# A change to a kernel

A Trainium2 kernel in Tile. Each change is traced through the code before it is run; then its result is given, and at the end why.

## The inputs

From the reference program:

~~~python
D_MODEL = 1024
BATCH = 1
SEQ = 512
DEPTH = 2
N_A_LAYERS = DEPTH // 2
N_B_LAYERS = DEPTH - N_A_LAYERS
HEAD_DIM = 64
MIX_WIDTH = D_MODEL
MEM_HEADS = 4
MEM_WIDTH = MEM_HEADS * HEAD_DIM
N_MEM = 256
LRU_WIDTH = MIX_WIDTH - MEM_WIDTH
LRU_BLOCKS = 6
LRU_BLOCK = LRU_WIDTH // LRU_BLOCKS
CONV_WIDTH = 4
LRU_C = 8.0
SWA_Q_HEADS = (MIX_WIDTH - MEM_WIDTH) // HEAD_DIM
SWA_KV_HEADS = 4
SWA_GROUP = SWA_Q_HEADS // SWA_KV_HEADS
KV_WIDTH = SWA_KV_HEADS * HEAD_DIM
WINDOW = 128
BLOCK = 128
ROPE_DIM = HEAD_DIM // 4
ROPE_THETA = 500000.0
D_FF = -(-8 * D_MODEL // (3 * 256)) * 256
A_IN_WIDTH = 2 * LRU_WIDTH + MEM_WIDTH
B_IN_WIDTH = SWA_Q_HEADS * HEAD_DIM + MEM_WIDTH
EPS = 1e-6
NEG_INF = -1e30
DEPTH_2 = 1
GRID_W = 64
CTX_LEN = 256
D_MIX = D_MODEL
D_MLSTM = D_MIX // 2
MLSTM_HEADS = 4
MLSTM_DH = D_MLSTM // MLSTM_HEADS
QKV_BLOCK = 4
N_QKV_BLOCKS = D_MLSTM // QKV_BLOCK
CONV_K = 3
CHUNK = 128
D_FOURIER = D_MIX - D_MLSTM
FOURIER_GROUPS = 4
N_EXPERT_GROUPS = 4
def setup_inputs(seed=0):
    out = dict(first_inputs(seed))
    for name, value in second_inputs(seed + 1).items():
        if name != "x":
            out[name + "_2"] = value
    return out
def setup_inputs(seed=0):
    import zlib
    import numpy as np
    out = dict(_drawn_inputs(seed))
    spreads = {}
    factors = {'b_gate_r': 4.741,
     'b_gate_i': 3.34,
     'sinks': 3.397,
     'ctx_2': 2.859,
     'b_ada_2': 3.359,
     'g_pre_mix_2': 3.141,
     'g_post_mix_2': 3.848,
     'g_post_ffn_2': 8.0,
     'conv_b_2': 4.97,
     'mlstm_norm_w_2': 7.524,
     'mlstm_skip_2': 8.0,
     'b_router_group_2': 4.276,
     'b_router_expert_2': 8.0}
    for name, (base, spread) in spreads.items():
        noise = np.random.default_rng([zlib.crc32(name.encode()), seed]).standard_normal(out[name].shape)
        drawn = base * np.exp(spread * noise) if base else spread * noise
        out[name] = jnp.asarray(drawn.astype(out[name].dtype))
    for name, factor in factors.items():
        out[name] = (out[name] * factor).astype(out[name].dtype)
    return out
~~~

## The kernel

This version passes the check below. Parts that the changes do not touch are left out, as marked.

~~~python
import math
from contextlib import nullcontext
import numpy as np
import concourse.bass as bass
import concourse.tile as tile
from concourse import mybir
F32 = mybir.dt.float32
F32R = mybir.dt.float32r
I32 = mybir.dt.int32
AF = mybir.ActivationFunctionType
ALU = mybir.AluOpType
AX = mybir.AxisListType
PSUM = bass.MemoryType.PSUM
DRAM = bass.MemoryType.DRAM
P = 128
T = 512
D = 1024
NM = 256
# ... lines 19 to 24 stand in the diff
def _cols(v):
    return np.ascontiguousarray(v.reshape(-1, P).T)
def _feat(x):
    n = x.shape[0]
    return np.ascontiguousarray(x.T.reshape(-1, P, n).transpose(1, 0, 2))
def _wchunks(w, width=256):
    k, m = w.shape
# ... lines 32 to 41 left out
FREE = NE - FIXED
ORDER_F = [0, 1, 2, 3, 4, 5]
ORDER_B = [1, 0, 5, 4, 3, 2]
def _pack(parts, table):
    at = 0
    out = []
    for name, a in parts:
        table[name] = (at, a.shape[1])
        at += a.shape[1]
        out.append(a)
    return np.ascontiguousarray(np.concatenate(out, 1))
def _consts():
# ... lines 54 to 73 left out
    first = np.where(c < P, NEG, mask).astype(f)
    return [("ident", np.eye(P, dtype=f))], [("perm", perm), ("ropec", C), ("ropes", S)], np.concatenate([first, mask], 1)
def _consts2():
# ... lines 77 to 81 left out
    ct, st = np.cos(a), -np.sin(a)
    st[0] = 1 - 2 * (n % 2)
    ft = np.concatenate([ct, st]).reshape(4, P, T).transpose(1, 0, 2).reshape(P, 4 * T)
# ... lines 85 to 87 left out
    posm, grp, grpt, eye = np.zeros((P, 6)), np.zeros((P, 8)), np.zeros((P, 64)), np.zeros((P, 8))
    for d, order in enumerate((ORDER_F, ORDER_B)):
        for j, ch in enumerate(order):
            for h in range(4):
                r = 32 * d + 4 * ch + h
                posm[r, j] = grp[r, 4 * d + h] = grpt[4 * d + h, r] = 1
    eye[:8] = np.eye(8)
    return ([("ft", ft.astype(f))],
            [("mf", np.where(s <= t, 0.0, NEG).astype(f)), ("mb", np.where(s >= t, 0.0, NEG).astype(f)),
             ("posm", posm.astype(f)), ("grp", grp.astype(f)), ("grpt", grpt.astype(f)), ("eye", eye.astype(f))],
# ... lines 98 to 133 left out
def prep(i):
# ... lines 135 to 141 left out
    parts += [("mem_norm", _cols(i["mem_norm"])), ("norm_kv", _cols(i["norm_kv"]))]
# ... lines 143 to 153 left out
    for d, n in enumerate(("b_if_fwd_2", "b_if_bwd_2")):
# ... lines 155 to 168 left out
    a["w_kv"] = _wchunks(i["w_kv_shared"])
    wb = i["w_in_b"][0]
    a["w_in_b"] = _wchunks(np.concatenate([wb[:, :768][:, Q_PERM], wb[:, 768:]], 1))
    for l in range(2):
# ... lines 173 to 179 left out
        a[f"w_fi{l}"] = np.ascontiguousarray(np.stack([g, u], 3).transpose(2, 1, 0, 3, 4).reshape(22, P, 8, 256))
        wf = i["w_ffn_out"][l].reshape(22, P, 4, 256)
        for p, (s, n) in enumerate(FFN_PARTS):
            a[f"w_fo{l}_{p}"] = np.ascontiguousarray(wf[s:s + n].transpose(2, 1, 0, 3))
# ... lines 184 to 211 left out
class Chunks:
    def __init__(self, tiles):
        self.t, self.n = tiles, tiles[0].shape[1]
# ... lines 215 to 217 left out
class Kern:
    def __init__(self, tc, I, O, tap=None):
        self.tc, self.nc, self.I, self.O = tc, tc.nc, I, O
# ... lines 221 to 225 left out
    def v(self, name):
        s, n = VEC[name]
        return self.vec[:, s:s + n]
    def c(self, name):
        if name in CST:
            s, n = CST[name]
            return self.cst[:, s:s + n]
        s, n = CS1[name]
        return self.cst1[:, s:s + n]
    def X1(self, dt=F32):
        return Chunks([self.px.tile([P, 2, T], dt, name="X1", bufs=4) for _ in range(4)])
    def split(self, hi, lo, src, scale=None):
        nc = self.nc
        if scale is None:
            ins = nc.scalar.copy(hi, src)
            nc.vector.tensor_sub(lo, src, hi.bitcast(F32))
            return ins
        else:
            nc.scalar.activation(hi, src, AF.Copy, scale=scale)
            nc.vector.scalar_tensor_tensor(lo, src, scale, hi.bitcast(F32), op0=ALU.mult, op1=ALU.subtract)
    def mm3(self, ps, wh, wl, xh, xl, start, stop):
        mm = self.nc.tensor.matmul
        mm(ps, lhsT=wh, rhs=xh, start=start, stop=False)
        mm(ps, lhsT=wh, rhs=xl, start=False, stop=False)
        mm(ps, lhsT=wl, rhs=xh, start=False, stop=stop)
    def wload(self, src, K, gain=None):
# ... lines 252 to 254 left out
        for k0 in range(0, K, 4):
            n = min(4, K - k0)
            hi = self.pw.tile([P, 4, 256], F32R, name="whi", bufs=self.wbufs)
            lo = self.pw.tile([P, 4, 256], F32R, name="wlo", bufs=self.wbufs)
            if raw is None:
                raw = self.pwr.tile([P, K, 256], F32, name="wraw", bufs=self.rawb)
                nc.sync.dma_start(raw, src)
            if gain is None:
                for k in range(0, n, 2):
                    k1 = min(n, k + 2)
                    self.split(hi[:, k:k1], lo[:, k:k1], raw[:, k0 + k:k0 + k1])
            else:
                for k in range(n):
                    self.split(hi[:, k], lo[:, k], raw[:, k0 + k], gain[:, k0 + k:k0 + k + 1])
# ... lines 269 to 286 stand in the diff
                ps.append(self.pps.tile([P, T], F32, name="mm", bufs=self.mmb))
            for k in ks:
# ... lines 289 to 300 stand in the diff
        nc.vector.tensor_scalar(x, x, 1.0 / dim, EPS, op0=ALU.mult, op1=ALU.add)
        nc.vector.reciprocal(y, s)
        nc.vector.tensor_mul(a, y, y)
        nc.vector.scalar_tensor_tensor(a, a, -0.5, x, op0=ALU.mult, op1=ALU.mult)
        nc.vector.scalar_tensor_tensor(y, a, 1.5, y, op0=ALU.add, op1=ALU.mult)
        return root
    def rstd_row(self, accs, N, out=None, dim=D):
        nc = self.nc
        nt = N // P
        ps = self.pps.tile([P, T], F32, name="ax", bufs=2)
        na = len(accs)
        for n, acc in enumerate(accs):
            for j in range(nt):
                nc.tensor.matmul(ps[:, j * na + n:j * na + n + 1], lhsT=acc[:, j * P:(j + 1) * P],
                                 rhs=self.ones[:, 0:1], start=True, stop=True)
        y = self.pt.tile([P, 4, 4], F32, name="rs_y", bufs=self.ab)
        x, s, r, a = (y[:, j, :nt] for j in range(4))
        nc.vector.reduce_sum(x, ps[:, :nt * na].rearrange("p (j n) -> p j n", n=na), axis=AX.X)
        self.rsqrt(r, x, s, a, dim)
        dg = self.tmp().rearrange("p (a b) -> p a b", b=P)
        nc.vector.tensor_mul(dg[:, :nt], self.c("ident")[:, None, :].to_broadcast([P, nt, P]),
                             r[:, :, None].to_broadcast([P, nt, P]))
        ps2 = self.pps.tile([P, T], F32, name="ax", bufs=2)
        nc.tensor.matmul(ps2[:, :N], lhsT=self.ones, rhs=dg[:, :nt].rearrange("p a b -> p (a b)"), start=True, stop=True)
        if out is None:
            return ps2[:, :N]
        nc.scalar.copy(out, ps2[:, :N])
    def tmp(self, n=T):
        t = self.pt.tile([P, T], F32, name=self.tag, bufs=self.tb)
        return t[:, :n]
    def sq_acc(self, accs, src, c, n=8, out=None):
        nc = self.nc
        w = src.shape[-1]
        if c == 0:
            accs.append(out[0] if out else self.pt.tile([P, T], F32, name="acc", bufs=self.ab)[:, :w])
            nc.scalar.activation(accs[0], src, AF.Square)
        elif c < n - 2:
            s = self.tmp(w)
            nc.scalar.activation(s, src, AF.Square)
            nc.gpsimd.tensor_add(accs[0], accs[0], s)
        else:
            accs.append(out[c - n + 3] if out else self.pt.tile([P, T], F32, name="sq2", bufs=2)[:, :w])
            nc.scalar.activation(accs[-1], src, AF.Square)
# ... lines 344 to 379 stand in the diff
        def each():
            groups[0] += 1
            if last and beside and steps:
                steps.pop()
                next(beside)
            if groups[0] * 13 // 33 > (groups[0] - 1) * 13 // 33 and (self.ada_next < 12 * (l + 1) or self.ada_rest):
                self.ada_step()
        for p, (s, n) in enumerate(FFN_PARTS):
# ... lines 388 to 418 stand in the diff
        mt = self.X1()
        for j in range(4):
            nc.sync.dma_start(mt.t[j][:, :, :NM], self.I["memT"][:, 2 * j:2 * j + 2])
        mh = self.p1.tile([P, 8, NM], F32R, name="ah")
        ml = self.p1.tile([P, 8, NM], F32R, name="al")
        acc = []
        for c in range(8):
            self.split(mh[:, c], ml[:, c], mt[:, c, :NM], self.v("mem_norm")[:, c:c + 1])
            self.sq_acc(acc, mt[:, c, :NM], c)
        rr = self.row_tile(NM)
        self.rstd_row(acc, NM, rr)
        self.mk, self.mv = [], []
        for l in range(2):
            mk = self.p1.tile([P, 2, NM], F32, name=f"mk{l}")
# ... lines 433 to 439 stand in the diff
                t = self.tmp(NM)
                nc.vector.tensor_mul(t, ps, rr)
                pt = self.pps.tile([P, T], F32, name="ax", bufs=2)
                for b in range(2):
                    nc.tensor.transpose(pt[:, b * P:(b + 1) * P], t[:, b * P:(b + 1) * P], self.c("ident"))
                nc.scalar.copy(mv[:, :, (m - 2) * P:(m - 1) * P], pt[:, :256].rearrange("p (b f) -> p b f", b=2))
            self.dense([self.I[f"w_mem{l}"][j] for j in range(2)], 8, mh, ml, NM, evac)
    def attend(self, q, k, v, yh, yl, y, sink=None):
        nc = self.nc
        st = self.pt.tile([P, 4, 4, 2], F32, name="at_s", bufs=3)
        mx, nm, sm, rc = (st[:, j] for j in range(4))
        pts = []
        for np_ in range(2):
            n2 = slice(2 * np_, 2 * np_ + 2)
            pss = [self.pps.tile([P, 2, 256], F32, name="at", bufs=2) for _ in range(2)]
            if sink is not None:
# ... lines 456 to 458 left out
            for i in range(2):
                n = 2 * np_ + i
                for r in range(2):
                    s = slice(64 * r, 64 * r + 64)
                    keys, o = k(n, s)
                    nc.tensor.matmul(pss[r][:, i, o:], lhsT=q[s, n * P:(n + 1) * P], rhs=keys, start=sink is None,
                                     stop=sink is None or i == 1)
            pT = self.p1.tile([P, 2, 2, 2, P], F32, name="pT", bufs=2)
            pts.append(pT)
            for r in range(2):
                nc.vector.reduce_max(mx[:, n2, r], pss[r], axis=AX.X)
                if sink is None:
# ... lines 471 to 474 left out
                e = self.pt.tile([P, 2, 256], F32, name="tmp", bufs=self.tb)
                px = self.pps.tile([P, 2, 2, P], F32, name="ax", bufs=2)
# ... lines 477 to 484 left out
                else:
                    nc.scalar.copy(pT[:, r], px)
        if sink is not None:
# ... lines 488 to 491 left out
        yb = self.pps.tile([P, 4, 2, 64], F32, name="ax", bufs=2)
        for n in range(4):
            for r in range(2):
                vs = [(b, v(n, b, r)) for b in range(2)]
                vs = [(b, x) for b, x in vs if x is not None]
                for b, x in vs:
                    nc.tensor.matmul(yb[:, n, r], lhsT=pts[n // 2][:, r, n % 2, b], rhs=x, start=b == vs[0][0], stop=b == 1)
        yt = self.pt.tile([P, 4, 2, 64], F32, name="tmp", bufs=self.tb)
        nc.vector.tensor_mul(yt, yb, rc[:, :, :, None].to_broadcast([P, 4, 2, 64]))
        px = self.pps.tile([P, 4, P], F32, name="ax", bufs=2)
        for n in range(4):
            nc.tensor.transpose(px[:, n], yt[:, n].rearrange("p r d -> p (r d)"), self.c("ident"))
        self.split(yh[:, y], yl[:, y], px.rearrange("p n q -> p (n q)"))
    def mem_attn(self, l, mq, yh, yl):
        mk, mv = self.mk[l], self.mv[l]
        for c in range(2):
            self.attend(mq[:, c], lambda n, s: (mk[s, c], 0),
                        lambda n, b, r: mv[:, b, c * P + 64 * r:c * P + 64 * r + 64], yh, yl, 6 + c)
# ... lines 510 to 525 left out
    def layer_a(self, h):
        nc = self.nc
        I = self.I
        xh = self.p1.tile([P, 8, T], F32R, name="xh")
        xl = self.p1.tile([P, 8, T], F32R, name="xl")
        acc = []
        g = self.v("norm_mix_pre0")
        for c in range(8):
            self.split(xh[:, c], xl[:, c], h[:, c], g[:, c:c + 1])
            self.sq_acc(acc, h[:, c], c)
        rr = self.row_tile()
        self.rstd_row(acc, T, rr)
# ... lines 538 to 547 left out
        yh = yl = None
        hs = self.X1()
        sc = self.p1.tile([P, 8, T], F32, name="ah")
        av, vv, zv = {}, {}, {}
        mq = hs.t[3]
        def lru1(c):
            xr = xrs.pop(c)
            y = self.tmp()
# ... lines 556 to 561 left out
            pr = [self.pps.tile([P, T], F32, name="ax", bufs=2) for _ in range(2)]
# ... lines 563 to 567 left out
            r = self.tmp()
# ... lines 569 to 576 left out
        def lru2(c):
            z, v, a = zv[c], vv[c], av[c]
            nc.scalar.activation(z, z, AF.Sqrt)
            nc.vector.memset(z[:, 0:1], 1.0)
            nc.vector.scalar_tensor_tensor(v, v, 0.5, z, op0=ALU.mult, op1=ALU.mult)
# ... lines 582 to 588 stand in the diff
                xrs[m] = t
                lru1(m)
                if m % 3 == 2:
                    for c in range(m - 2, m + 1):
                        lru2(c)
            elif m < 8:
                nc.vector.tensor_mul(mq[:, m - 6], ps, rr)
                if m == 7:
                    st["yh"] = self.p1.tile([P, 8, T], F32R, name="ah")
                    st["yl"] = self.p1.tile([P, 8, T], F32R, name="al")
                    self.mem_attn(0, mq, st["yh"], st["yl"])
            else:
                c = m - 8
                nc.vector.tensor_mul(t, ps, rr)
                nc.scalar.activation(t, t, AF.Gelu_apprx_tanh)
                nc.vector.tensor_mul(t, t, hs[:, c])
                self.split(st["yh"][:, c], st["yl"][:, c], t)
# ... lines 606 to 625 stand in the diff
        I = self.I
        n1 = sum(n for _, n in CS1.values())
        self.cst1 = self.p1.tile([P, n1], F32, name="cst1")
        nc.sync.dma_start(self.cst1, I["cst1"])
        kv = self.p1.tile([P, 4, T], F32, name="kv")
        kT = kv[:, :2]
        vt = kv[:, 2:].rearrange("p a (b c) -> p (a b) c", b=2)
        sk = self.p1.tile([P, 2, 12], F32, name="sk")
        nc.sync.dma_start(sk[:, 0], I["sinks"].to_broadcast([P, 12]))
        nc.vector.tensor_scalar(sk[:, 1], sk[:, 0], -1.0, None, op0=ALU.mult)
        t = self.tmp()
        nc.sync.dma_start(t, I["masks"])
        self.masks = self.p1.tile([P, 2, 256], F32R, name="mk0")
# ... lines 639 to 655 stand in the diff
        def swa(c):
            kc = c // 3
            def keys(n, s):
                return (kT[s, kc, :P], P) if n == 0 else (kT[s, kc, (n - 1) * P:(n + 1) * P], 0)
# ... lines 660 to 666 stand in the diff
                    self.mem_attn(1, qm.t[3], yh, yl)
                return
            t = self.tmp()
            nc.vector.tensor_mul(t, ps, rr)
            self.rope(qm[:, m], t)
            swa(m)
        self.dense([I["w_in_b"][j] for j in range(4)], 8, xh, xl, T, evac_q, gain=self.v("norm_mix_pre1"),
# ... lines 674 to 681 stand in the diff
            nc.sync.dma_start(po, I["pos"][:, 4 * f:4 * f + 4])
            for c in range(4):
                nc.gpsimd.tensor_add(h[:, 4 * f + c], h[:, 4 * f + c], po[:, c])
        context = self.context()
        mix, acc = self.ffn(1, xh, xl, rr, context)
        self.rstd_row(acc, T, acc2)
        for _ in context:
            pass
        return mix
# ... lines 691 to 693 left out
    def ada_start(self):
        nc = self.nc
        self.sc = self.pt.tile([P, 2, 8], F32, name="silc")
        for j, n in enumerate(("c", "c_ctx")):
# ... lines 698 to 700 left out
    def ada_step(self):
# ... lines 702 to 704 left out
        if j < 24:
            self.ada_next += 1
            raw = self.pwr.tile([P, 8, 256], F32, name="wraw", bufs=self.rawb)
            nc.sync.dma_start(raw, self.I["w_ada"][j])
            for w in range(2 if j < 8 else 1):
                t = self.tmp(256)
# ... lines 711 to 717 left out
        for j, w, t in rest:
            ps = self.pps.tile([P, T], F32, name="ax", bufs=2)
# ... lines 720 to 724 left out
            else:
                r, o = divmod((j - 8) * 256, D)
                ro = self.tmp()[0:1].rearrange("o (a b) -> o a b", a=2)
# ... lines 728 to 736 left out
    def conv3(self, out, x, n):
        nc = self.nc
        for c in range(4):
            y = self.tmp(n)
# ... lines 741 to 747 left out
    def gates(self, act, xm, n, c0):
        nc = self.nc
        nt = n // P
        ps = self.pps.tile([P, 2, 2, 8, 4], F32, name="ax", bufs=2)
        for t in range(nt):
            for k in range(8):
                src = (act, xm)[k // 4]
                nc.tensor.matmul(ps[:, :, :, c0 + t], lhsT=src[:, k % 4, t * P:(t + 1) * P], rhs=self.wc[:, k],
                                 start=k == 0, stop=k == 7)
        nc.scalar.copy(self.Gt[:, :, :, c0:c0 + nt], ps[:, :, :, c0:c0 + nt])
    def tokens(self, dst, src, w, bd, n):
        nc = self.nc
        for t in range(n // P):
            ps = self.pps.tile([P, 4, P], F32, name="mm", bufs=self.mmb)
            for c in range(4):
                nc.tensor.matmul(ps[:, c], lhsT=src[:, c, t * P:(t + 1) * P], rhs=bd[:, w, c], start=True, stop=True)
            nc.vector.tensor_copy(dst(t), ps)
    def context(self):
        nc, I, p1 = self.nc, self.I, self.p1
# ... lines 767 to 770 left out
        cx = p1.tile([P, 8, NC], F32, name="xh")
# ... lines 772 to 775 left out
        bt = [p1.tile([P, 2, 4, P], F32, name="pT", bufs=2) for _ in range(2)]
        nc.sync.dma_start(bt[0], I["w_qkvT"][:, 0:2])
        nc.sync.dma_start(bt[1][:, 0], I["w_qkvT"][:, 2])
        x2 = p1.tile([P, 2, 8, NC + 2], F32R, name="xl")
        xh, xl = x2[:, 0], x2[:, 1]
        accs = []
        for w in range(2):
            self.split(xh[:, :, NC + 1 - w], xl[:, :, NC + 1 - w], self.modc[:, w, 0:8])
        for c in range(8):
            self.split(xh[:, c, :NC], xl[:, c, :NC], cx[:, c], self.gs[:, 1, c:c + 1])
            self.sq_acc(accs, cx[:, c], c)
        yield
        ps = self.pps.tile([P, 8, 2, 2, 4], F32, name="ax", bufs=2)
        for c in range(4):
            nc.tensor.matmul(ps[:, c], lhsT=bt[0][:, 0, c], rhs=wif[:, c], start=True, stop=False)
            nc.tensor.matmul(ps[:, c], lhsT=bt[0][:, 1, c], rhs=wif[:, 4 + c], start=False, stop=True)
        for c in range(4):
            nc.tensor.matmul(ps[:, 4 + c], lhsT=bt[1][:, 0, c], rhs=wif[:, 8 + c], start=True, stop=True)
        nc.scalar.copy(self.wc, ps)
# ... lines 795 to 801 stand in the diff
            nc.vector.tensor_mul(t, ps[:, :NC], rr)
            nc.scalar.activation(self.xmc[:, m], t, AF.Identity, bias=cs[:, m:m + 1])
        yield
        self.w2 = {j: self.wload(I["w_in2"][j], 8) for j in range(2)}
        self.dense([I["w_in2"][j] for j in range(2)], 8, xh, xl, NC + 2, evac, first=2, loaded=self.w2)
    def mix_in(self, h, mix, rr):
        nc = self.nc
        xh = self.X1(F32R)
        xu = self.pm.tile([P, 2, 4, T], F32, name="X4")
        self.xm, self.u = xu[:, 0], xu[:, 1]
        self.tmp()
        xl = self.pm.tile([P, 8, T], F32R, name="X3")
        self.post_norm(mix, rr, self.v("norm_ffn_post1"), h, self.gs[:, 0], xh, xl, rr,
# ... lines 815 to 821 stand in the diff
        self.dense([None] * 2, 8, xh, xl, T, evac, loaded=self.w2)
        self.conv3(self.act, self.xm, T)
    def renorm(self, h, rr):
        nc = self.nc
        self.xh = self.X1(F32R)
        self.xl = self.pm.tile([P, 8, T], F32R, name="X3")
        t = self.pq.tile([P, 8, T], F32, name="qk")
        for c in range(8):
            nc.gpsimd.tensor_mul(t[:, c], h[:, c], rr)
            nc.vector.tensor_scalar(t[:, c], t[:, c], self.gs[:, 0, c:c + 1], self.modc[:, 0, c:c + 1], op0=ALU.mult,
                                    op1=ALU.add)
            self.split(self.xh[:, c], self.xl[:, c], t[:, c])
    def zu(self, m):
# ... lines 835 to 837 left out
        hi = self.pz.tile([P, 8, P], F32R, name="zhi", bufs=2)
        lo = self.pz.tile([P, 8, P], F32R, name="zlo", bufs=2)
        for k in (0, 4):
            self.split(hi[:, k:k + 4], lo[:, k:k + 4], raw[:, k:k + 4])
        ps = self.pps.tile([P, T], F32, name="dn", bufs=2)
        for k in range(8):
            self.mm3(ps, hi[:, k], lo[:, k], self.xh[:, k], self.xl[:, k], k == 0, k == 7)
        if m < 4:
            nc.scalar.activation(self.sz[:, m], ps, AF.Silu)
        else:
            nc.scalar.copy(self.u[:, m - 4], ps)
    def qkv(self, wb):
# ... lines 850 to 852 left out
        for w in range(2):
            for c in range(4):
                ps = self.pps.tile([P, T], F32, name="mm", bufs=self.mmb)
                nc.tensor.matmul(ps, lhsT=wb[:, w, c], rhs=self.act[:, c], start=True, stop=True)
                nc.scalar.copy(qk[:, w, c], ps)
        self.tokens(lambda t: self.ktok[:, 2 + t], self.act, 1, wb, T)
        self.tokens(lambda t: self.vext[:, 2 + t, :, 0:P], self.xm, 2, wb, T)
    def gate_rows(self, pa):
        nc = self.nc
        F, B = slice(0, 32), slice(32, 64)
        dirs = ((F, slice(None), P - 1), (B, slice(None, None, -1), 0))
        gt = self.pps.tile([P, P], F32, name="ax", bufs=2)
# ... lines 865 to 876 left out
        for q, o, _ in dirs:
# ... lines 878 to 880 left out
        for q, o, _ in dirs:
# ... lines 882 to 885 left out
        for q, _, e in dirs:
            nc.vector.tensor_scalar(end[q, 0:6], posm[q], cm[q, e:e + 1], None, op0=ALU.mult)
            nc.vector.tensor_scalar(end[q, 6:12], posm[q], b[q, e:e + 1], None, op0=ALU.mult)
        ps = self.pps.tile([P, P], F32, name="ax", bufs=2)
        nc.tensor.matmul(ps[0:8, 0:12], lhsT=self.c2("grp")[0:64], rhs=end, start=True, stop=True)
# ... lines 891 to 894 left out
        ps = self.pps.tile([P, P], F32, name="ax", bufs=2)
# ... lines 896 to 899 left out
        for q, _, e in dirs:
# ... lines 901 to 913 left out
        ps = self.pps.tile([P, P], F32, name="ax", bufs=2)
# ... lines 915 to 919 left out
        px = self.pps.tile([P, 2, P], F32, name="ax", bufs=2)
        for j, x in enumerate((t1, t2)):
# ... lines 922 to 925 left out
        nc.scalar.copy(self.idr, self.c("ident"))
        self.mask = pa.tile([P, 2, P], F32R, name="mask")
        for d, n in enumerate(("mf", "mb")):
            nc.scalar.copy(self.mask[:, d], self.c2(n))
# ... lines 930 to 932 left out
    def mlstm(self, h, pb):
        nc = self.nc
        hout = pb.tile([P, 4, P], F32, name="hout", bufs=2)
        s_ps = self.pps.tile([P, 4, P], F32, name="mm", bufs=self.mmb)
        for ch in range(4):
            t = slice(ch * P, ch * P + P)
# ... lines 939 to 941 left out
        for d in range(2):
            r = 4 * d + h
            order = (ORDER_F, ORDER_B)[d]
# ... lines 945 to 949 left out
            for j in range(5):
                ch = order[j]
                cps = self.pps.tile([P, T], F32, name="mm", bufs=self.mmb)
# ... lines 953 to 959 left out
            mps = self.pps.tile([P, 4, P], F32, name="ax", bufs=2)
# ... lines 961 to 971 left out
            for ch in range(4):
                pos = order.index(2 + ch) - 1
                p1 = self.pps.tile([P, 2, 256], F32, name="mm", bufs=self.mmb)
                t = slice(ch * P, ch * P + P)
# ... lines 976 to 997 left out
        hps = self.pps.tile([P, T], F32, name="ax", bufs=2)
# ... lines 999 to 1002 left out
        t = self.tmp()
# ... lines 1004 to 1006 left out
        yh, yl = (self.pm.tile([P, T], F32R, name=n, bufs=4) for n in ("X5", "X6"))
        self.split(yh, yl, t)
        self.yh.append(yh)
        self.yl.append(yl)
    def channels(self, pa):
        nc = self.nc
        wfo = self.pt.tile([P, 4, P], F32, name="tmp", bufs=self.tb)
        nc.sync.dma_start(wfo, self.I["w_four"])
        dftc = self.pt.tile([P, 2, P], F32, name="tmp", bufs=self.tb)
        nc.sync.dma_start(dftc, self.I["dftc"])
        self.cw = pa.tile([P, 4, 2, P], F32, name="cw")
        for j in range(2):
            ps = self.pps.tile([P, 4, P], F32, name="mm", bufs=self.mmb)
            nc.tensor.matmul(ps, lhsT=dftc[:, j], rhs=wfo, start=True, stop=True)
            nc.scalar.copy(self.cw[:, :, j], ps)
    def fourier_in(self, pb):
# ... lines 1023 to 1026 left out
        for j, op in enumerate((ALU.add, ALU.subtract)):
# ... lines 1028 to 1031 left out
        for j in range(4):
            ps = self.pps.tile([P, 4, P], F32, name="mm", bufs=self.mmb)
# ... lines 1034 to 1036 left out
            nc.scalar.copy(pq[:, j], ps)
        ps = self.pps.tile([P, 4, P], F32, name="mm", bufs=self.mmb)
        for g in range(4):
            nc.tensor.matmul(ps[0:1, g], lhsT=u[:, g, H:H + 1], rhs=self.cw[:, g, 0], start=True, stop=True)
        nc.scalar.copy(pq[0:1, 2], ps[0:1])
    def fourier(self, pb):
# ... lines 1043 to 1046 left out
        for g in range(4):
            ps = self.pps.tile([P, T], F32, name="mm", bufs=self.mmb)
            for j in range(4):
                nc.tensor.matmul(ps, lhsT=self.pqf[:, j, g], rhs=ft[:, j], start=j == 0, stop=j == 3)
            self.split(yf[:, 0, g], yf[:, 1, g], ps)
            self.yh.append(yf[:, 0, g])
            self.yl.append(yf[:, 1, g])
    def row_bcast(self, out, r):
        self.nc.sync.dma_start(out, self.modr[r:r + 1].to_broadcast([P, D]))
    def cols_rstd(self, out, ssq, dim=D):
        t = self.pt.tile([P, 3, 4], F32, name="rs_t", bufs=2)
        t = t[:, :, :ssq.shape[-1]]
# ... lines 1059 to 1066 left out
    def mix_out(self, h, ph):
        nc, tc, I, pr = self.nc, self.tc, self.I, self.pr
        with tc.tile_pool(name="pc", bufs=1, reuse_waits="tile") as pc:
            self.pt = pc
            row0, row1 = (pc.tile([P, D], F32, name="row", bufs=2) for _ in range(2))
            self.row_bcast(row0, 0)
            self.row_bcast(row1, 2)
            self.cst3 = pc.tile([P, sum(n for _, n in CS3.values())], F32, name="cst3")
            nc.sync.dma_start(self.cst3, I["cst3"])
            n4 = sum(n for _, n in CS4.values())
# ... lines 1077 to 1088 left out
            cps = self.pps.tile([P, 2, 20], F32, name="ax", bufs=2)
# ... lines 1090 to 1092 left out
            cps = self.pps.tile([P, 2, 20], F32, name="ax", bufs=2)
# ... lines 1094 to 1097 left out
            lps = self.pps.tile([P, 3, 4, 20], F32, name="ax", bufs=2)
            for t in range(4):
                for f in range(2):
                    px = self.pps.tile([P, 4, P], F32, name="mm", bufs=self.mmb)
                    for c in range(4):
                        nc.tensor.transpose(px[:, c], h[:, 4 * f + c, t * P:(t + 1) * P], self.c("ident"))
                    nc.scalar.copy(self.x3[t][:, f * T:(f + 1) * T], px)
# ... lines 1105 to 1111 left out
            def evac(f, t, ps):
                o = slice(f * T, (f + 1) * T)
                nc.vector.tensor_mul(y[:, t, o], ps, row0[:, o])
                q = slice(t * P, (t + 1) * P)
                nc.scalar.activation(hT[:, 4 * f:4 * f + 4, q], ps.rearrange("p (a b) -> p a b", b=P), AF.Square,
                                     accum_out=ssq[:, f, t:t + 1])
                px = self.pps.tile([P, 4, P], F32, name="mm", bufs=self.mmb)
                for c in range(4):
                    nc.tensor.transpose(px[:, c], y[:, t, (4 * f + c) * P:(4 * f + c + 1) * P], self.c("ident"))
                nc.scalar.copy(hT[:, 4 * f:4 * f + 4, q], px)
                for k in range(4 * f, 4 * f + 4):
                    nc.tensor.matmul(lps[:, 1 + f, t], lhsT=hT[:, k, q], rhs=wg[:, k], start=k == 4 * f,
                                     stop=k == 4 * f + 3)
# ... lines 1125 to 1129 left out
            def finish(t):
                st = pc.tile([P, 6], F32, name="st", bufs=4)
                rs1, rs2, x, a, b = (st[:, j:j + 1] for j in range(5))
# ... lines 1133 to 1135 left out
                nc.scalar.activation(hT[:, :, t * P:(t + 1) * P], self.x3[t].rearrange("p (a b) -> p a b", b=P), AF.Square,
# ... lines 1137 to 1151 left out
            for f in range(2):
# ... lines 1153 to 1158 left out
                def wk(k):
                    s = slice(k % 2 * T, (k % 2 + 1) * T)
                    return w[k // 2][0][:, s], w[k // 2][1][:, s]
                def mm(ps, k, t):
                    s = slice(t * P, (t + 1) * P)
                    self.mm3(ps, self.yh[k][:, s], self.yl[k][:, s], *wk(k), k == 0, k == 7)
                if f == 0:
                    ps = [self.pps.tile([P, T], F32, name="mm", bufs=self.mmb) for _ in range(4)]
# ... lines 1167 to 1169 left out
                    for t in range(4):
                        evac(f, t, ps[t])
                        nc.vector.tensor_copy(lg[:, t], lps[:, 1, t])
                else:
                    for t in range(4):
                        ps = self.pps.tile([P, T], F32, name="mm", bufs=self.mmb)
# ... lines 1176 to 1179 left out
                        evac(f, t, ps)
# ... lines 1181 to 1188 left out
    def whilo(self, src, eng=None):
        hi = self.pr.tile([P, D], F32R, name="ehi", bufs=4)
        lo = self.pr.tile([P, D], F32R, name="elo", bufs=4)
        self.nc.scalar.copy(hi, src)
        (eng or self.nc.vector).tensor_sub(lo, src, hi.bitcast(F32))
        return hi, lo
    def gather(self, src):
        xg = self.pr.tile([P, D], F32, name="xg", bufs=3)
        self.nc.gpsimd.indirect_dma_start(out=xg, out_offset=None, in_=self.h2d[:],
                                          in_offset=bass.IndirectOffsetOnAxis(ap=src, axis=0))
        return xg
    def route_start(self, pc):
        nc = self.nc
        self.tp = self.pps.tile([P, 64], F32, name="ax", bufs=2)
# ... lines 1203 to 1234 left out
        rp = self.pps.tile([P, 16], F32, name="mm", bufs=self.mmb)
# ... lines 1236 to 1280 left out
    def route_more(self, pe):
        nc = self.nc
        rp = self.pps.tile([P, 16], F32, name="mm", bufs=self.mmb)
        nc.tensor.matmul(rp, lhsT=self.ones, rhs=self.cum[:, 4], start=True, stop=True)
        at = [0]
        room = pe.tile([P, D], F32, name="yo", bufs=3)
        def part(a, b):
            at[0] += a * b
            return room[:, at[0] - a * b:at[0]].rearrange("p (a b) -> p a b", a=a)
        sf = part(2, 64).rearrange("p s (e b) -> p s e b", b=4)
        nc.vector.tensor_copy(sf[:, 0], self.srci.rearrange("p (e b) -> p e b", b=4))
        nc.vector.tensor_copy(sf[:, 1], self.dsti.rearrange("p (e b) -> p e b", b=4))
        d, oh = part(FREE, FREE), part(FREE, FREE)
        w = part(1, 16 + 2 * FREE)[:, 0]
# ... lines 1295 to 1297 left out
        sq = [P, FREE, FREE]
        nc.vector.tensor_sub(d, c[:, None].to_broadcast(sq), c[:, :, None].to_broadcast(sq))
        nc.vector.tensor_tensor(d, d, self.c4("tie2").rearrange("p (a b) -> p a b", a=FREE), op=ALU.is_gt)
        nc.vector.reduce_sum(rank, d, axis=AX.X)
        nc.vector.tensor_tensor(oh, rank[:, None].to_broadcast(sq), self.c4("io")[:, :, None].to_broadcast(sq),
                                op=ALU.is_equal)
        for out, col in ((self.rowf, self.c4("er1")), (self.srcf[:, 0], sf[:, 0, FIXED:, 0]),
                         (self.dstf[:, 0], sf[:, 1, FIXED:, 0]), (self.srcf[:, 1, :2], sf[:, 0, FIXED:, 1]),
                         (self.dstf[:, 1, :2], sf[:, 1, FIXED:, 1])):
            n = out.shape[-1]
            nc.vector.tensor_mul(d[:, :n], oh[:, :n], col[:, None].to_broadcast([P, n, FREE]))
            nc.vector.reduce_sum(sm[:, :n], d[:, :n], axis=AX.X)
            if out is self.rowf:
# ... lines 1311 to 1322 left out
    def left_out(self, pe):
# ... lines 1324 to 1332 left out
        for out, col in ((self.srcm, sf[:, 0]), (self.dstm, sf[:, 1]), (self.rowm, self.c4("er"))):
            nc.vector.tensor_mul(m, oh, col[:, None].to_broadcast([P, MORE, 64]))
            nc.vector.reduce_sum(sm, m, axis=AX.X)
            if out is self.rowm:
                nc.vector.tensor_scalar(sm, sm, self.c4("pi"), None, op0=ALU.add)
            nc.vector.tensor_copy(out, sm)
    def moe(self, ph):
        nc, tc, I, pm = self.nc, self.tc, self.I, self.pm
        with tc.tile_pool(name="pe", bufs=1, reuse_waits="tile") as pe:
# ... lines 1342 to 1362 left out
            def transposed(src, n, pool=pm, tags=("X5", "X6"), bufs=4):
                out = []
                for f in range(n // 4):
                    px = self.pps.tile([P, 4, P], F32, name="ax", bufs=2)
# ... lines 1367 to 1369 left out
                    hi, lo = (pool.tile([P, T], F32R, name=n, bufs=bufs).rearrange("p (a b) -> p a b", b=P)
# ... lines 1371 to 1384 left out
            def gate_up(it, k1, first=False):
                if it.k == 0:
                    it.ps = [[self.pps.tile([P, T], F32, name="mm", bufs=6) for _ in range(2)] for _ in it.blocks]
                    it.w = [load(it, j) for j in range(4)]
                for k in range(it.k, k1):
                    with after(self.placed) if first else nullcontext(), after(self.scaled) if first else nullcontext():
                        hi, lo = self.whilo(it.w[k // 2][:, k % 2])
                    for xt, ps in zip(it.xt, it.ps):
                        xh, xl = xt[k // 4]
# ... lines 1394 to 1404 left out
            def down(it):
# ... lines 1406 to 1408 left out
                yps = [[self.pps.tile([P, T], F32, name="mm", bufs=6) for _ in range(2)] for _ in it.blocks]
                for k in range(4):
                    hi, lo = self.whilo(w[k // 2][:, k % 2])
# ... lines 1412 to 1462 left out
    def final(self, O):
        nc, tc = self.nc, self.tc
        with tc.tile_pool(name="pf", bufs=1, reuse_waits="tile") as pf:
# ... lines 1466 to 1482 left out
    def second(self, h, mix, rr, pw):
        nc, tc, I, pm = self.nc, self.tc, self.I, self.pm
        self.tb, self.pt, self.tag = 4, pm, "X6"
        self.act = Chunks([pm.tile([P, 1, T], F32, name="X5", bufs=4) for _ in range(4)])
        with tc.tile_pool(name="pq", bufs=1, reuse_waits="tile") as pq, \
                tc.tile_pool(name="pa", bufs=1, reuse_waits="tile") as pa, \
                tc.tile_pool(name="pt2", bufs=1, reuse_waits="tile") as pt:
# ... lines 1490 to 1506 left out
            pz = tc.alloc_tile_pool(name="pz", bufs=1, side="right", reuse_waits="tile")
            with tc.tile_pool(name="pml", bufs=1, reuse_waits="tile") as pb:
# ... lines 1509 to 1528 left out
    def run(self):
# ... lines 1530 to 1533 left out
        self.ab = 2
        with tc.tile_pool(name="p0", bufs=1, reuse_waits="tile") as p0, tc.tile_pool(name="pm2", bufs=1, reuse_waits="tile") as pm2, \
                tc.tile_pool(name="px", bufs=1, reuse_waits="tile") as px, \
                tc.tile_pool(name="pd", bufs=1, space=DRAM) as pd:
# ... lines 1538 to 1564 left out
            pw = tc.alloc_tile_pool(name="pw", bufs=1, side="right", reuse_waits="tile")
            with tc.tile_pool(name="ph", bufs=1, reuse_waits="tile") as ph:
                h = ph.tile([P, 8, T], F32, name="h")
                with tc.tile_pool(name="p1", bufs=1, reuse_waits="tile") as p1, \
                        tc.tile_pool(name="pt1", bufs=1, reuse_waits="tile") as pt, \
                        tc.tile_pool(name="pps1", bufs=1, space=PSUM, reuse_waits="tile") as pps:
# ... lines 1571 to 1577 left out
                    xh, xl, rr = self.layer_a(h)
                    mix = self.layer_b(h, xh, xl, rr, acc2)
                with tc.tile_pool(name="pm", bufs=1, reuse_waits="tile") as pm:
                    self.pm = pm
                    with tc.tile_pool(name="pps2", bufs=1, space=PSUM, reuse_waits="tile") as pps:
                        self.pps = pps
                        self.second(h, mix, acc2, pw)
                    self.pps = pps = tc.alloc_tile_pool(name="pps3", bufs=1, space=PSUM, reuse_waits="tile")
                    self.mmb = 6
                    pr = tc.alloc_tile_pool(name="pr", bufs=1, side="right", reuse_waits="tile")
# ... lines 1588 to 1598 left out
    I = {k: nc.dram_tensor(k + "_in", a.shape, mybir.dt.from_np(a.dtype), kind="ExternalInput").ap()
         for k, a in arrays.items()}
# ... lines 1601 to 1605 left out
~~~

## The check

Each version is built for the chip and then run in the instruction-level simulator with its race detector on. The run must end, and the outputs must be finite and agree with the reference within bounds. A version can fail by a data race, a semaphore race, a deadlock, NaN or inf, wrong values, a read of memory that it has not written, or a refusal by the build. The simulator fills memory that was never written with NaN and refuses most reads of bytes that still belong to an earlier tile. Tile gives a tile its slot at its first write; tiles of one tag take their slots in the order in which the code first writes them, while other ready work may be reordered; a deadlock over slots is found when the kernel is built.

## Change 1, to the kernel above

~~~diff
--- before.py
+++ after.py
@@ -19,6 +19,8 @@
 DFF = 2816
 EPS = 1e-6
 NEG = -1e30
+ALL = slice(0, T)
+HALVES = (slice(0, T // 2), slice(T // 2, T))
 FFN_PARTS = [(0, 8), (8, 7), (15, 7)]
 HEAD_ORDER = [0, 3, 1, 4, 2, 5, 6, 9, 7, 10, 8, 11]
 Q_PERM = np.concatenate([np.arange(h * 64, h * 64 + 64) for h in HEAD_ORDER])
@@ -269,18 +271,14 @@
             out.append((hi, lo))
         return out
     def dense(self, chunks, K, xh, xl, N, evac, first=4, gain=None, order=None, each=None, split_last=False, ks=None,
-              loaded=None):
+              loaded=None, head=0, tail=0, mid=None):
         M = len(chunks) * 2
         order = order or list(range(M))
         ks = ks or list(range(K))
         loaded = loaded or {}
-        i = 0
-        g = first
-        while i < M:
-            grp = order[i:i + g]
-            i += g
-            g = 1 if split_last and i + 2 >= M else 2
+        def group(grp, s):
             ps = []
+            n = s.stop - s.start
             for m in grp:
                 if m // 2 not in loaded:
                     loaded[m // 2] = self.wload(chunks[m // 2], K, gain)
@@ -289,12 +287,30 @@
                 for m, p in zip(grp, ps):
                     hi, lo = loaded[m // 2][k // 4]
                     o = (m % 2) * P
-                    self.mm3(p[:, :N], hi[:, k % 4, o:o + P], lo[:, k % 4, o:o + P], xh[:, k, :N], xl[:, k, :N],
+                    self.mm3(p[:, :n], hi[:, k % 4, o:o + P], lo[:, k % 4, o:o + P], xh[:, k, s], xl[:, k, s],
                              k == ks[0], k == ks[-1])
             for m, p in zip(grp, ps):
-                evac(m, p[:, :N])
+                evac(m, p[:, :n], s)
+        def halved(ms, mid=None):
+            for j, s in enumerate(HALVES):
+                for i in range(0, len(ms), 2):
+                    group(ms[i:i + 2], s)
+                    if each and j:
+                        each()
+                if mid and j == 0:
+                    mid()
+        if head:
+            halved(order[:head])
+        i = head
+        g = 2 if head else first
+        while i < M - tail:
+            group(order[i:i + g], slice(0, N))
+            i += g
+            g = 1 if split_last and i + 2 >= M else 2
             if each:
                 each()
+        if tail:
+            halved(order[M - tail:], mid)
     def rsqrt(self, y, x, s, a, dim):
         nc = self.nc
         root = nc.scalar.activation(s, x, AF.Sqrt, bias=self.v("eps"), scale=1.0 / dim)
@@ -344,36 +360,51 @@
     def row_tile(self, n=T):
         t = self.pt.tile([P, T], F32, name="rrow", bufs=self.ab)
         return t[:, :n]
-    def post_norm(self, mix, rr, gain, h, next_gain, xh, xl, out, sq=None):
+    def post_norm(self, mix, rr, gain, h, next_gain, xh, xl, out, sq=None, s=ALL):
         nc = self.nc
         acc = []
+        n = s.stop - s.start
         for c in range(8):
-            t = self.tmp()
-            nc.vector.scalar_tensor_tensor(t, mix[:, c], gain[:, c:c + 1], rr, op0=ALU.mult, op1=ALU.mult)
-            (nc.gpsimd if c % 2 else nc.vector).tensor_add(h[:, c], h[:, c], t)
-            self.split(xh[:, c], xl[:, c], h[:, c], None if next_gain is None else next_gain[:, c:c + 1])
-            self.sq_acc(acc, h[:, c], c, out=sq)
-        self.rstd_row(acc, T, out)
-    def residual(self, mix, acc, gain, h, next_gain):
-        rr = self.rstd_row(acc, T)
+            t = self.tmp(n)
+            nc.vector.scalar_tensor_tensor(t, mix[:, c, s], gain[:, c:c + 1], rr, op0=ALU.mult, op1=ALU.mult)
+            (nc.gpsimd if c % 2 else nc.vector).tensor_add(h[:, c, s], h[:, c, s], t)
+            self.split(xh[:, c, s], xl[:, c, s], h[:, c, s], None if next_gain is None else next_gain[:, c:c + 1])
+            self.sq_acc(acc, h[:, c, s], c, out=sq)
+        self.rstd_row(acc, n, out[:, s])
+    def residual(self, acc, gain, h, next_gain):
         xh = self.p1.tile([P, 8, T], F32R, name="xh")
         xl = self.p1.tile([P, 8, T], F32R, name="xl")
         rr2 = self.row_tile()
-        self.post_norm(mix, rr, gain, h, next_gain, xh, xl, rr2)
-        return xh, xl, rr2
-    def out_proj(self, chunks, yh, yl):
+        def part(s, mix):
+            rr = self.rstd_row([a[:, s] for a in acc], s.stop - s.start)
+            self.post_norm(mix, rr, gain, h, next_gain, xh, xl, rr2, s=s)
+        return part, xh, xl, rr2
+    def out_proj(self, chunks, yh, yl, gain, h, next_gain):
         mix = self.X1()
-        acc = []
-        def evac(m, ps):
-            self.sq_acc(acc, ps, m)
-            self.nc.vector.tensor_copy(mix[:, m], ps)
-        self.dense(chunks, 8, yh, yl, T, evac, split_last=True, ks=[6, 7, 0, 1, 2, 3, 4, 5])
-        return mix, acc
-    def ffn(self, l, xh, xl, rr, beside=None):
+        acc = self.accs()
+        part, *out = self.residual(acc, gain, h, next_gain)
+        def evac(m, ps, s):
+            self.sq_part(acc, ps, m, s)
+            self.nc.vector.tensor_copy(mix[:, m, s], ps)
+        self.dense(chunks, 8, yh, yl, T, evac, ks=[6, 7, 0, 1, 2, 3, 4, 5], tail=4, mid=lambda: part(HALVES[0], mix))
+        part(HALVES[1], mix)
+        return out
+    def accs(self):
+        return [self.pt.tile([P, T], F32, name="acc", bufs=self.ab)] + [
+            self.pt.tile([P, T], F32, name="sq2", bufs=2) for _ in range(2)]
+    def sq_part(self, accs, src, c, s):
+        nc = self.nc
+        if c == 0 or c > 5:
+            nc.scalar.activation(accs[max(c - 5, 0)][:, s], src, AF.Square)
+        else:
+            t = self.tmp(src.shape[-1])
+            nc.scalar.activation(t, src, AF.Square)
+            nc.gpsimd.tensor_add(accs[0][:, s], accs[0][:, s], t)
+    def ffn(self, l, xh, xl, rr, beside=None, post=None):
         nc = self.nc
         mix = self.X1()
-        acc = []
-        first = 4
+        acc = self.accs()
+        mid = None
         groups = [0]
         last = False
         steps = [0]
@@ -388,31 +419,36 @@
             ah = self.p1.tile([P, 8, T], F32R, name="ah")
             al = self.p1.tile([P, 8, T], F32R, name="al")
             gt = {}
-            def evac(m, ps):
+            def evac(m, ps, t0):
                 j = m // 2
-                t = self.tmp()
+                t = self.tmp(ps.shape[-1])
+                nc.vector.tensor_mul(t, ps, rr[:, t0])
                 if m % 2 == 0:
-                    nc.vector.tensor_mul(t, ps, rr)
                     nc.scalar.activation(t, t, AF.Silu)
                     gt[j] = t
                 else:
-                    nc.vector.tensor_mul(t, ps, rr)
                     (nc.gpsimd if j % 2 else nc.vector).tensor_mul(t, t, gt.pop(j))
-                    self.split(ah[:, j], al[:, j], t)
-            self.dense([self.I[f"w_fi{l}"][s + j] for j in range(n)], 8, xh, xl, T, evac, first=first, each=each)
-            first = 2
+                    self.split(ah[:, j, t0], al[:, j, t0], t)
+            self.dense([self.I[f"w_fi{l}"][s + j] for j in range(n)], 8, xh, xl, T, evac, first=2, each=each,
+                       head=0 if p else 4)
             last = p == len(FFN_PARTS) - 1
-            def evac2(m, ps):
+            def evac2(m, ps, t0):
                 if p == 0:
-                    nc.vector.tensor_copy(mix[:, m], ps)
+                    nc.vector.tensor_copy(mix[:, m, t0], ps)
                 else:
-                    nc.vector.tensor_add(mix[:, m], mix[:, m], ps)
+                    nc.vector.tensor_add(mix[:, m, t0], mix[:, m, t0], ps)
                 if last:
-                    self.sq_acc(acc, mix[:, m], m)
+                    self.sq_part(acc, mix[:, m, t0], m, t0)
             if last and beside:
                 next(beside)
+            if last and post:
+                part, *out = self.residual(acc, *post)
+                mid = lambda: part(HALVES[0], mix)
             self.dense([self.I[f"w_fo{l}_{p}"][j] for j in range(4)], n, ah, al, T, evac2, first=2, each=each,
-                       split_last=last)
+                       split_last=last, tail=4 if mid else 0, mid=mid)
+        if post:
+            part(HALVES[1], mix)
+            return out
         return mix, acc
     def mem_kv(self):
         nc = self.nc
@@ -433,7 +469,7 @@
             mv = self.p1.tile([P, 2, 256], F32, name=f"mv{l}")
             self.mk.append(mk)
             self.mv.append(mv)
-            def evac(m, ps):
+            def evac(m, ps, _):
                 if m < 2:
                     nc.vector.tensor_mul(mk[:, m], ps, rr)
                     return
@@ -582,7 +618,7 @@
             nc.vector.tensor_tensor_scan(hs[:, c], a, v, 0.0, op0=ALU.mult, op1=ALU.add)
         xrs = {}
         st = {}
-        def evac(m, ps):
+        def evac(m, ps, _):
             t = self.tmp()
             if m < 6:
                 nc.vector.tensor_mul(t, ps, rr)
@@ -606,20 +642,20 @@
         self.dense([I["w_in_a"][j] for j in range(7)], 8, xh, xl, T, evac)
         self.tap("yA_h", st["yh"].bitcast(F32))
         self.tap("yA_l", st["yl"].bitcast(F32))
-        mix, acc = self.out_proj([I["w_out0"][j] for j in range(4)], st["yh"], st["yl"])
-        xh, xl, rr = self.residual(mix, acc, self.v("norm_mix_post0"), h, self.v("norm_ffn_pre0"))
+        xh, xl, rr = self.out_proj([I["w_out0"][j] for j in range(4)], st["yh"], st["yl"], self.v("norm_mix_post0"), h,
+                                   self.v("norm_ffn_pre0"))
         self.tap("hA1", h)
-        mix, acc = self.ffn(0, xh, xl, rr)
-        xh, xl, rr = self.residual(mix, acc, self.v("norm_ffn_post0"), h, None)
+        xh, xl, rr = self.ffn(0, xh, xl, rr, post=(self.v("norm_ffn_post0"), h, None))
         self.tap("hA2", h)
         return xh, xl, rr
-    def rope(self, out, src):
-        nc = self.nc
-        ps = self.pps.tile([P, T], F32, name="ax", bufs=2)
+    def rope(self, out, src, s=ALL):
+        nc = self.nc
+        n = s.stop - s.start
+        ps = self.pps.tile([P, T], F32, name="ax", bufs=2)[:, :n]
         nc.tensor.matmul(ps, lhsT=self.c("perm"), rhs=src, start=True, stop=True)
-        t = self.tmp()
-        nc.vector.tensor_mul(t, ps, self.c("ropes"))
-        nc.gpsimd.tensor_mul(out, src, self.c("ropec"))
+        t = self.tmp(n)
+        nc.vector.tensor_mul(t, ps, self.c("ropes")[:, s])
+        nc.gpsimd.tensor_mul(out, src, self.c("ropec")[:, s])
         nc.gpsimd.tensor_add(out, out, t)
     def layer_b(self, h, xh, xl, rr, acc2):
         nc = self.nc
@@ -639,17 +675,17 @@
         nc.scalar.copy(self.masks, t.rearrange("p (a b) -> p a b", a=2))
         self.idr = self.p1.tile([P, P], F32R, name="mv0")
         nc.scalar.copy(self.idr, self.c("ident"))
-        def evac_kv(m, ps):
-            t = self.tmp()
-            nc.vector.tensor_mul(t, ps, rr)
+        def evac_kv(m, ps, s):
+            t = self.tmp(T // 2)
+            nc.vector.tensor_mul(t, ps, rr[:, s])
             if m < 2:
-                self.rope(kT[:, m], t)
+                self.rope(kT[:, m, s], t, s)
                 return
-            pt = self.pps.tile([P, 4, P], F32, name="ax", bufs=2)
-            for b in range(4):
+            pt = self.pps.tile([P, 2, P], F32, name="ax", bufs=2)
+            for b in range(2):
                 nc.tensor.transpose(pt[:, b], t[:, b * P:(b + 1) * P], self.c("ident"))
-            nc.scalar.copy(vt[:, :, (m - 2) * P:(m - 1) * P], pt)
-        self.dense([I["w_kv"][j] for j in range(2)], 8, xh, xl, T, evac_kv, gain=self.v("norm_kv"))
+            nc.scalar.copy(vt[:, s.start // P:s.stop // P, (m - 2) * P:(m - 1) * P], pt)
+        self.dense([I["w_kv"][j] for j in range(2)], 8, xh, xl, T, evac_kv, gain=self.v("norm_kv"), head=4)
         qm = self.X1()
         yh = self.p1.tile([P, 8, T], F32R, name="ah")
         yl = self.p1.tile([P, 8, T], F32R, name="al")
@@ -660,7 +696,7 @@
             def vals(n, b, r):
                 return vt[:, n - 1 + b, kc * P + 64 * r:kc * P + 64 * r + 64] if n + b else None
             self.attend(qm[:, c], keys, vals, yh, yl, c, sk[:, :, 2 * c:2 * c + 2])
-        def evac_q(m, ps):
+        def evac_q(m, ps, _):
             if m >= 6:
                 nc.vector.tensor_mul(qm[:, m], ps, rr)
                 if m == 7:
@@ -674,8 +710,8 @@
                    first=2, order=[6, 7, 0, 1, 2, 3, 4, 5])
         self.tap("yB_h", yh.bitcast(F32))
         self.tap("yB_l", yl.bitcast(F32))
-        mix, acc = self.out_proj([I["w_out1"][j] for j in range(4)], yh, yl)
-        xh, xl, rr = self.residual(mix, acc, self.v("norm_mix_post1"), h, self.v("norm_ffn_pre1"))
+        xh, xl, rr = self.out_proj([I["w_out1"][j] for j in range(4)], yh, yl, self.v("norm_mix_post1"), h,
+                                   self.v("norm_ffn_pre1"))
         self.tap("hB1", h)
         for f in range(2):
             po = self.p1.tile([P, 4, T], F32, name="kv")
@@ -795,7 +831,7 @@
         rr = self.row_tile(NC)
         self.rstd_row(accs, NC, rr)
         cs = p1.tile([P, 4], F32, name="cs")
-        def evac(m, ps):
+        def evac(m, ps, _):
             nc.vector.tensor_copy(cs[:, m:m + 1], ps[:, NC:NC + 1])
             nc.vector.tensor_copy(self.sW[:, m:m + 1], ps[:, NC + 1:NC + 2])
             t = self.tmp(NC)
@@ -815,7 +851,7 @@
                        [self.act[:, j] for j in range(3)])
         self.actc = Chunks([self.pt2.tile([P, 2, NM], F32, name="tmp", bufs=3) for _ in range(2)])
         self.conv3(self.actc, self.xmc, NM)
-        def evac(m, ps):
+        def evac(m, ps, _):
             t = self.tmp()
             nc.vector.tensor_mul(t, ps, rr)
             nc.scalar.activation(self.xm[:, m], t, AF.Identity, bias=self.sW[:, m:m + 1])
~~~

### Trace

1. Hunks in order.
 - Constants `ALL` and `HALVES` are added (two slices of 256 columns).
 - `dense` gains `head`, `tail` and `mid`. `group(grp, s)` writes "mm" PSUM tiles over a slice, and `halved` runs the same outputs over half 0, then half 1, with `mid()` after half 0.
 - `post_norm` takes a slice `s`. `residual` returns a closure `part(s, mix)`.
 - `out_proj` takes `acc = self.accs()`, one "acc" tile and two "sq2" tiles, and calls `part` as `mid` and again at the end.
 - `sq_part` squares into slices of those three tiles, through a "tmp" tile for c 1 to 5.
 - `ffn` uses `accs`, `head=4` in part 0, `tail=4` with `mid`, and `post`.
 - The `evac` callbacks gain a third argument. `rope` and `evac_kv` work on halves. `layer_a` and `layer_b` call the new signatures.

2. Python shape of `dense`. For `out_proj`, M = 8, tail = 4, head = 0, first = 4. The `while i < 4` loop runs once with `order[0:4]` and `slice(0, 512)`. Then `halved([4,5,6,7], mid)` runs: s = 0:256 gives groups (4,5) and (6,7), then `mid()`; s = 256:512 gives (4,5) and (6,7). Every output is computed once per column. `p[:, :n]` has n = 256, which stays inside one 2 KiB bank. The chain flags come from `ks[0]` = 6 and `ks[-1]` = 5, as before. The loop arithmetic is sound.

3. Are all callbacks adapted? `mem_kv`, `layer_a`, `evac_q`, `context`, `mix_in`, `evac_kv`, `evac` and `evac2` of `ffn`, and `out_proj` all take three arguments. `mix_out` has its own `evac(f, t, ps)`, which its own loop calls. The printed callers agree.

4. Indexing. `mix[:, m, s]` goes through `Chunks`, whose getter is left out, but `mt[:, c, :NM]` already uses three indices there. `rstd_row` with N = 256 gives nt = 2; its columns are `ps[:, :2 * 3]`, and its scale is still 1/1024 because the full feature dimension is summed. Nothing is out of bounds here.

5. `evac_kv` in halves. s = 256:512 writes `vt[:, 2:4, ...]` from two transposes of a 256-wide `t`. `rope` takes `ropes[:, s]` against a 256-wide PSUM slice. Token blocks 0 to 3 are each covered once. The values follow.

6. Initialisation of the accumulators in `sq_part`. In `out_proj`, c = 0 writes `accs[0][:, 0:512]` in the first group, and c 1 to 3 add to it whole. For c = 4 and 5, each half adds to its own columns. For c = 6, `accs[1][:, s]` is written per half; for c = 7, `accs[2][:, s]`. Before `part(HALVES[0])`, columns 0:256 of all three tiles are written, and that part reads only those. No unwritten read arises.

7. Lifetimes of "sq2". `accs()` asks for `self.pt.tile([P, T], F32, name="sq2", bufs=2)` twice. Call them S1 and S2. Their first writes are `nc.scalar.activation(accs[max(c - 5, 0)][:, s], src, AF.Square)` for m = 6 and 7 in half 0, so both slots of the tag are now taken. Their last accessors are the same line for m = 6 and 7 in half 1, and the `rstd_row` matmuls of `part(HALVES[1], mix)`. Neither tile can be released before those.

8. What does `mid` take meanwhile? `part(HALVES[0])` first runs `rstd_row` on `a[:, 0:256]`, which only reads. Then `post_norm` with `sq=None` starts its own list `acc = []`. At c = 0 `sq_acc` takes another "acc" tile. At c = 6, `c < n - 2` is 6 < 6, false, so it reaches `self.pt.tile([P, T], F32, name="sq2", bufs=2)`: tile S3, and at c = 7 tile S4. The pool `self.pt`, tag "sq2" and count 2 are the same. S3 can take a slot only when S1 or S2 is released.

9. Can the scheduler run half 1 first, so that S1 is released and S3 then gets its slot? Releasing S1 needs the `rstd_row` matmuls in `part(HALVES[1])`, which write an "ax" tile. But `post_norm` for half 0 ends with `self.rstd_row(acc, n, out[:, s])`, whose accumulators include S3 and S4. Its last "ax" tile `ps2` is written from `dg`, which depends on the sum over S3 and S4. In the order of the tag, that `ps2` is first written before the "ax" tile of `part(HALVES[1])`. So S3 waits for S1, S1 for a later "ax" tile, that tile for `ps2`, and `ps2` for S3. The cycle is closed.

10. A second cycle backs it up through "tmp". `dg = self.tmp()` in the half-0 `rstd_row` comes before the "tmp" tiles of half 1, where `sq_part` for c = 4 and 5 takes `t = self.tmp(...)`. Half 1 therefore cannot finish `accs[0][:, 256:512]`, which the final `rstd_row` reads. The size of `self.tb` does not matter, since first writes keep their order.

11. Was this safe before? The old `out_proj` finished its squares, and `rr = self.rstd_row(acc, T)` read S1 and S2 fully before `post_norm` asked for new "sq2" tiles. Nothing after that touched S1 or S2, so they were released in time. The change moves two accessors past the new request.

12. "acc" count: the old tile and the new one of `post_norm` need two slots. `self.ab = 2` stands in `run`, although other settings of it may be left out. At `part(HALVES[1])`, the "acc" of half 0 is done. This alone would close with two.

13. Remaining places. `ffn(0, ..., post=...)` has the same shape: the two "sq2" tiles of `accs()` first written in half 0 of the tail, then `mid` with `post_norm`; the same cycle occurs again. `ffn(1)` has no `post`, so `mid` is None. Whether `wbufs` holds chunks 2 and 3 across both halves depends on lines left out. PSUM operands of the new instructions stay on ScalarE and VectorE; `nc.gpsimd.tensor_add` in `sq_part` and `post_norm` reads SBUF tiles only.

14. Weighing. The indices, shapes and values of the halving are coherent. The certain fault is the slot cycle on "sq2" in the first `out_proj` of `layer_a`: four tiles are needed at once where two slots exist, and the release of the first two sits behind the third. It depends on no schedule, and the build is where it should surface, as a deadlock over slots.

Verdict before the run: it deadlocks (chance of passing: 3 in 100).

### Result

The version deadlocked.

~~~text
DeadlockException: Deadlock detected!
Tile whi_2245 (needed by I-2249, InstTensorCopy from kernel.py::242) is waiting for a slot of tag 'whi' (without tag= or offset=, a tile's tag is its name) of pool 'pw' (bufs=4); all of that tag's slots are held by whi_1985, whi_1993, whi_2057, whi_2065.
Tile mm_2071 (needed by I-2073, InstMatmult from kernel.py::250) is waiting for a slot of tag 'mm' (without tag= or offset=, a tile's tag is its name) of pool 'pps1' (bufs=4); all of that tag's slots are held by mm_1764, mm_1765, mm_1999, mm_2000.
Tile sq2_1735 (needed by I-1736, InstActivation from kernel.py::359) is waiting for a slot of tag 'sq2' (without tag= or offset=, a tile's tag is its name) of pool 'pt1' (bufs=2); all of that tag's slots are held by sq2_1377, sq2_1378.
Tile wraw_2339 (needed by I-2340, InstDMACopy from kernel.py::263) is waiting for a slot of tag 'wraw' (without tag= or offset=, a tile's tag is its name) of pool 'pw' (bufs=2); all of that tag's slots are held by wraw_2247, wraw_2317.
If the tiles on a line above must be live at the same time, raise bufs= for their tag or give some of them another tag.
  line 1638, in kernel: with tile.TileContext(nc) as tc:
~~~

## Trying a fix

Steps 7 to 9 found this: sq2_1735 (I-1736) is S3, the held sq2_1377 and sq2_1378 are S1 and S2, and bufs=2. The other waits queue behind it. A repair can give the half-0 squares room without a new slot, in both `out_proj` and `ffn`.

~~~diff
--- before.py
+++ after.py
@@ -378,5 +378,5 @@
         def part(s, mix):
             rr = self.rstd_row([a[:, s] for a in acc], s.stop - s.start)
-            self.post_norm(mix, rr, gain, h, next_gain, xh, xl, rr2, s=s)
+            self.post_norm(mix, rr, gain, h, next_gain, xh, xl, rr2, [a[:, s] for a in acc], s)
         return part, xh, xl, rr2
     def out_proj(self, chunks, yh, yl, gain, h, next_gain):
~~~

`sq_acc` takes exactly three outputs, and the three accumulators' columns `s` are free once the first `rstd_row` has read them, so no new "acc" or "sq2" tile is requested and no space is added. The other half keeps its own columns. The tail's two chunks fit the four "whi" slots. What remains is a hidden fault in the halved `ffn` or `evac_kv`, or a count on a left-out line; this is the smaller weight. Chance of passing: 86 in 100.

The patched version passed the check.

The run confirms the patch: the build now completes and the outputs agree, though the patched version was not run on a chip. It cures the fault. Each new square already follows, through `h` and `rr`, the matmuls that read its columns, so no overlap between the halves is given up, and the halving stays whole. `ffn(0, ...)` is mended by the same line.

## Why change 1 failed

The deciding rule, stated with the check, is that Tile gives a tile its slot at its first write and that tiles of one tag are first written in code order. A request made between the halves therefore cannot wait for a release that lies behind its own result.

Before the change, the whole `rstd_row(acc, T)` read came before `post_norm` asked for "sq2", and nothing touched the earlier tiles afterwards.

On a chip. The build stops while the instructions are being ordered, so no program exists and nothing reaches a chip.

The trace in hindsight. Steps 7 to 9 decided it, and they hold.

The order arguments of steps 9 and 10 rest on printed lines; the message names neither 'ax' nor 'tmp', so which of the two edges the builder met is not shown. The repeat in `ffn(0, ...)` that step 13 names was not seen on its own; the patched version changes the shared `part`, so it lacks that repeat too. The doubt about `wbufs` rested on left-out lines: the message gives bufs=4 for 'whi', and the patched version builds with this unchanged. Step 12 rested on a possibly overridden `self.ab`; the message names no 'acc' wait.

To carry over. When a pass is split so that a helper runs between two halves, list the tiles still live across the split. If they hold all the slots of a tag from which the helper requests a further tile, check that one of them can be released without the helper's own output and without a tile whose first write must come after the helper's in its tag.
